# A change to a kernel

A Trainium2 kernel in raw Bass. Each change is traced through the code before it is run; then its result is given, and at the end why.

## The inputs

From the reference program:

~~~python
D_MODEL = 1024
BATCH = 1
SEQ = 512
DEPTH = 1
CHUNK = 64
N_META = 16
META_PAD = (CHUNK - N_META % CHUNK) % CHUNK
RMS_EPS = 1e-6
GLA_HEADS = 4
GLA_DK = D_MODEL // 8
GLA_DV = D_MODEL // 4
GLA_GATE_RANK = 16
GLA_GATE_NORM = 16.0
GLA_QK = GLA_HEADS * GLA_DK
GLA_VW = GLA_HEADS * GLA_DV
SSD_D_INNER = 2 * D_MODEL
SSD_HEADDIM = 64
SSD_HEADS = SSD_D_INNER // SSD_HEADDIM
SSD_GROUPS = 4
SSD_HPG = SSD_HEADS // SSD_GROUPS
SSD_STATE = 128
SSD_CONV = 4
SSD_BC = SSD_GROUPS * SSD_STATE
SSD_XBC = SSD_D_INNER + 2 * SSD_BC
PEER_HEADS = 8
PEER_N_KEYS = 128
PEER_N_EXPERTS = PEER_N_KEYS * PEER_N_KEYS
PEER_KEY_DIM = 256
PEER_HALF = PEER_KEY_DIM // 2
PEER_TOPK = 16
PEER_BLOCK = 256
IN_SPLITS = (GLA_QK, GLA_QK, GLA_VW, GLA_VW, GLA_GATE_RANK, SSD_D_INNER, SSD_XBC, SSD_HEADS, D_MODEL, D_MODEL)
IN_WIDTH = GLA_QK * 2 + GLA_VW * 2 + GLA_GATE_RANK + SSD_D_INNER + SSD_XBC + SSD_HEADS + 2 * D_MODEL
MIX_W = D_MODEL
HEAD_DIM = 64
ATTN_W = MIX_W // 2
def setup_inputs(seed=0):
    out = dict(first_inputs(seed))
    for name, value in second_inputs(seed + 1).items():
        if name != "x":
            out[name + "_2"] = value
    return out
def setup_inputs(seed=0):
    import zlib
    import numpy as np
    out = dict(_drawn_inputs(seed))
    spreads = {}
    factors = {'attn_sinks_2': 5.375,
     'mix_post_norm_2': 3.501,
     'ffn_pre_norm_2': 3.547,
     'conv_b_2': 6.953,
     'ffn_post_norm_2': 4.627}
    for name, (base, spread) in spreads.items():
        noise = np.random.default_rng([zlib.crc32(name.encode()), seed]).standard_normal(out[name].shape)
        drawn = base * np.exp(spread * noise) if base else spread * noise
        out[name] = __import__('jax').numpy.asarray(drawn.astype(out[name].dtype))
    for name, factor in factors.items():
        out[name] = (out[name] * factor).astype(out[name].dtype)
    return out
~~~

## The kernel

This version passes the check below. Parts that the changes do not touch are left out, as marked.

~~~python
from contextlib import ExitStack
import numpy as np
import concourse.bass as bass
from concourse import mybir
F32 = mybir.dt.float32
F32R = mybir.dt.float32r
U32 = mybir.dt.uint32
ALU = mybir.AluOpType
ACT = mybir.ActivationFunctionType
AX = mybir.AxisListType.X
P = 128
D = 1024
KD = D // P
SEQ = 512
META = 16
L = META + SEQ
NB = SEQ // P
# ... lines 18 to 25 left out
A_HEADS, A_HD, KV_HEADS = 8, 64, 2
R_HEADS = 4
# ... lines 28 to 38 left out
CONST_AT, CONST2_AT = places(CONST_W), places(CONST2_W)
# ... lines 40 to 58 left out
    rot = np.zeros((P, P))
# ... lines 60 to 77 left out
        self.banks = ctx.enter_context(nc.psum_tensor("banks", [P, 8, 512], F32))
        self.consts = ctx.enter_context(nc.sbuf_tensor("consts", [P, CONST_N], F32))
        self.consts2 = None
# ... lines 81 to 87 left out
            def _(sp):
                for s in self.in_use:
                    sp.sem_clear(s)
# ... lines 91 to 93 left out
    def const(self, name):
        if name in CONST2_AT:
            a, b = CONST2_AT[name]
            return self.consts2[:, a:b]
        a, b = CONST_AT[name]
        return self.consts[:, a:b]
# ... lines 100 to 103 left out
        def _(sp):
            for to, source in pairs:
                sp.dma_start(to, source).then_inc(loaded, 16)
            sp.wait_ge(loaded, 16 * len(pairs))
# ... lines 108 to 111 left out
        def _(sp):
            sp.dma_start(to, source).then_inc(stored, 16)
            sp.wait_ge(stored, 16)
def norm_phase(k, name, src, dst, weight, groups, tiles, n, add=None):
# ... lines 116 to 118 left out
    squared, square_used, summed, root, recip, scaled = k.sems(name, "squared square_used summed root recip scaled")
    with ExitStack() as ctx:
        sq = ctx.enter_context(nc.sbuf_tensor(f"{name}_sq", [P, 2, n], F32))
        std = ctx.enter_context(nc.sbuf_tensor(f"{name}_std", [P, 2, n], F32))
        rstd = ctx.enter_context(nc.sbuf_tensor(f"{name}_rstd", [P, 2, n], F32))
        eps = ctx.enter_context(nc.sbuf_tensor(f"{name}_eps", [P, 1], F32))
        ones = k.const("ones")
        inv = 1.0 / (tiles * P)
# ... lines 127 to 179 left out
    nc.tensor.matmul(to, w[0], x[0], start=start, stop=False)
    nc.tensor.matmul(to, w[0], x[1], start=False, stop=False)
    return nc.tensor.matmul(to, w[1], x[0], start=False, stop=stop)
# ... lines 183 to 188 left out
        def _(act):
            for t in range(tiles):
                nc.scalar.activation(high[:, t, :], src[:, t, :], ACT.Copy).then_inc(high_done, 1)
        @block.vector
        def _(dve):
            for t in range(tiles):
                dve.wait_ge(high_done, t + 1)
                nc.vector.tensor_tensor(low[:, t, :], src[:, t, :], high[:, t, :].bitcast(F32), ALU.subtract).then_inc(low_done, 1)
# ... lines 197 to 212 left out
        def sb(nm, shape, dt=F32):
            return ctx.enter_context(nc.sbuf_tensor(f"{name}_{nm}", shape, dt))
# ... lines 215 to 233 left out
            def _(pool):
                split_source(pool, nc.gpsimd.tensor_tensor, range(1, kt, 3), x_low_pool)
            @block.sync
            def _(sp):
                with sp.Fori(0, mt // U) as g:
                    for r in range(U):
                        sp.wait_ge(low_done, g * U + (r + 1))
                        sp.dma_start(raw[:, r % raws, :],
                                     w_dram[bass.ds(g * U + r, 1), :, at:at + kt * P].rearrange("a p n -> (a p) n")
                                     ).then_inc(w_in[r % raws], 16)
# ... lines 244 to 248 left out
                        nc.tensor.transpose(turn[:, c * P:(c + 1) * P], source[:, c, 0:P], k.const("ident"))
# ... lines 250 to 291 left out
                def turn(g, first):
                    for r in range(U):
                        split(dve, g, r)
                        if r:
                            finish_tile(dve, g, r - 1)
                        elif not first:
                            finish_tile(dve, g - 1, U - 1)
# ... lines 299 to 361 left out
    SC = GLA_DK ** -0.5
# ... lines 363 to 368 left out
        def sb(n, shape):
            return ctx.enter_context(nc.sbuf_tensor(f"{name}_{n}", shape, F32))
# ... lines 371 to 379 left out
        att, attm = sb("att", [P, NB, P]), sb("attm", [META, META])
        S = sb("S", [P, 8, GLA_DV])
        B = k.banks
        ident, tri = k.const("ident"), k.const("tri16")
# ... lines 384 to 393 left out
            def _(sp):
                with sp.Fori(0, GLA_HEADS) as h:
                    sp.wait_ge(v_done, h + 1)
                    for to, source, arrived in ((raw[:, 0, :], wq, q_in), (raw[:, 1, :], wk, k_in),
                                                (raw[:, 2:4, :].rearrange("p c n -> p (c n)"), wv, v_in)):
                        sp.dma_start(to, source[bass.ds(h, 1)].rearrange("a p n -> (a p) n")).then_inc(arrived, 16)
            @block.gpsimd
            def _(pool):
                with pool.Fori(0, GLA_HEADS) as h:
                    pool.wait_ge(gate_done, h + 1)
                    nc.gpsimd.tensor_copy(gate_h[:], gate_w[:, bass.ds(h * P, P)]).then_inc(head_gate, 1)
# ... lines 405 to 552 left out
    B = k.banks
# ... lines 554 to 558 left out
        def sb(nm):
            return ctx.enter_context(nc.sbuf_tensor(f"{name}_{nm}", [P, n], F32))
# ... lines 561 to 619 left out
                nc.tensor.matmul(B[0:META, 1, m], k.const("ones")[0:META, 0:META], a[0:META, m], start=True, stop=True)
                for half in range(2):
                    nc.tensor.matmul(B[:, 2 + half, 0:nx], k.const(f"half{half}"), a[:, 0:nx], start=True, stop=True)
                nc.tensor.matmul(B[:, 4, 0:SSD_HEADS], k.const("ones")[0:META, :], a[0:META, m], start=True, stop=True
                                 ).then_inc(sums, 1)
def ssd_phase(k, name, hn, w_xbc, conv, skip, dt, acum, e_acum, to_end, e_total, e_total_m, y, spare):
    nc = k.nc
    B = k.banks
# ... lines 628 to 632 left out
     diff, absd, seg, m_ready, kv_done, decayed, state, inter_scaled, y_done, y_tok, y_turned, y_out, passed, passed_pool) = k.sems(
# ... lines 634 to 636 left out
        def sb(n, shape):
            return ctx.enter_context(nc.sbuf_tensor(f"{name}_{n}", shape, F32))
# ... lines 639 to 646 left out
        S, decay = sb("S", [P, 4, H * HD]), sb("decay", [P, H * HD])
        yt = sb("yt", [P, 2, H * HD])
        ident = k.const("ident")
# ... lines 650 to 923 left out
    B = k.banks
# ... lines 925 to 933 left out
        def sb(nm, shape, dt=F32):
            return ctx.enter_context(nc.sbuf_tensor(f"{name}_{nm}", shape, dt))
        raw = sb("raw", [P, RING, KD * P])
        high, low = sb("high", [P, 2, KD * P], F32R), sb("low", [P, 2, KD * P], F32R)
        eps, std, by_token, r_all = sb("eps", [P, 1]), sb("std", [P, NB]), sb("by_token", [P, NB]), sb("r_all", [P, SEQ])
        with nc.Block() as block:
            @block.sync
            def _(sp):
                for m in range(TILES):
                    if m >= RING:
                        sp.wait_ge(low_done, m - RING + 1)
                    sp.dma_start(raw[:, m % RING, :], w_q[m]).then_inc(w_in[m % RING], 16)
# ... lines 946 to 960 left out
                            last = nc.tensor.matmul(B[:, BUF, b:b + 1], total[:, b * P:(b + 1) * P], k.const("ones")[:, 0:1],
                                                    start=True, stop=True)
# ... lines 963 to 971 left out
                    last = nc.tensor.transpose(turned[:, c * P:(c + 1) * P], normed[:, c, 0:P], k.const("ident"))
# ... lines 973 to 1049 left out
        def _(sp):
            for to, source in pairs:
                sp.dma_start(to, source).then_inc(begun, 16)
# ... lines 1053 to 1063 left out
    B = k.banks
# ... lines 1065 to 1083 left out
        def sb(n, shape, dt=F32):
            return ctx.enter_context(nc.sbuf_tensor(f"{name}_{n}", shape, dt))
# ... lines 1086 to 1091 left out
        picked, total = sb("picked", [P, 3, H * TOPK]), sb("total", [P, H])
# ... lines 1093 to 1169 left out
                        last = nc.tensor.transpose(B[:, 4, j * P:(j + 1) * P], picked[:, j, :], k.const("ident"))
# ... lines 1171 to 1191 left out
                        nc.tensor.matmul(iota, k.const("ident"), k.const("iota"), start=True, stop=True)
                        nc.tensor.matmul(iota16, k.const("ident"), k.const("iota16"), start=True, stop=True).then_inc(tables, 1)
# ... lines 1194 to 1219 left out
                    last = nc.tensor.transpose(B[:, c, 0:P], sparse[:, c * P:(c + 1) * P], k.const("ident"))
# ... lines 1221 to 1232 left out
                def copy_out(n):
                    act.wait_ge(spread_done, n + 1)
                    half = n // GROUPS
                    if n % GROUPS == 0 and half:
                        act.wait_ge(w_stored, 16 * STORES * half)
                    i = (n % GROUPS) * PER
                    nc.scalar.activation(out[:, :, i:i + PER], B[:, 2 + n % 2, :].rearrange("p (t n) -> p n t", t=PER), ACT.Copy
                                         ).then_inc(copied, 1)
# ... lines 1241 to 1476 left out
def ssd_out_phase(k, name, w_z, w_up, w_gb, x, y, pair, norm_weight, mixed):
    nc = k.nc
    B = k.banks
# ... lines 1480 to 1494 left out
    with ExitStack() as ctx:
        def sb(nm, shape, dt=F32):
            return ctx.enter_context(nc.sbuf_tensor(f"{name}_{nm}", shape, dt))
        raw = sb("raw", [P, RING, KD * P])
        high, low = sb("high", [P, 2, KD * P], F32R), sb("low", [P, 2, KD * P], F32R)
        silu, sq, std = sb("silu", [P, 2, SEQ]), sb("sq", [P, 4, SEQ]), sb("std", [P, SEQ])
        eps = sb("eps", [P, 1])
        with nc.Block() as block:
            @block.sync
            def _(sp):
                for m in range(END):
                    if m >= RING:
                        sp.wait_ge(low_done, m - RING + 1)
                    sp.dma_start(raw[:, m % RING, :], sources[m]).then_inc(w_in[m % RING], 16)
# ... lines 1509 to 1529 left out
                        nc.tensor.matmul(B[:, BUF + g % 2, :], k.const("ones"), sq[:, 0, :], start=True, stop=True
                                         ).then_inc(square_sum, 1)
# ... lines 1532 to 1579 left out
            def _(dve):
# ... lines 1581 to 1584 left out
                def gate(m):
# ... lines 1586 to 1598 left out
                def scale(t):
                    dve.wait_ge(recip, t // 4 + 1)
                    dve.wait_ge(gated, t + 1)
                    nc.vector.scalar_tensor_tensor(y[:, t, :], y[:, t, :], norm_weight[:, t:t + 1], std[:], ALU.mult, ALU.mult
                                                   ).then_inc(scaled, 1)
# ... lines 1604 to 1630 left out
def gla_out_phase(k, name, w_gout, w_up, w_ga, w_out, x, o, pair, norm_weight, mixed, h):
    nc = k.nc
    B = k.banks
# ... lines 1634 to 1642 left out
    with ExitStack() as ctx:
        def sb(nm, shape, dt=F32):
            return ctx.enter_context(nc.sbuf_tensor(f"{name}_{nm}", shape, dt))
        raw = sb("raw", [P, RING, KD * P])
        high, low = sb("high", [P, 2, KD * P], F32R), sb("low", [P, 2, KD * P], F32R)
        gates, sq, std = sb("gates", [P, 2, SEQ]), sb("sq", [P, KD, SEQ]), sb("std", [P, GLA_HEADS, SEQ])
        eps = sb("eps", [P, 1])
        with nc.Block() as block:
            @block.sync
            def _(sp):
                for m in range(END):
                    if m >= RING:
                        sp.wait_ge(low_done, m - RING + 1)
                    sp.dma_start(raw[:, m % RING, :], sources[m]).then_inc(w_in[m % RING], 16)
# ... lines 1657 to 1675 left out
                            nc.tensor.matmul(B[:, BUF + g, :], k.const("ones"), sq[:, 2 * g, :], start=True, stop=True
                                             ).then_inc(square_sum, 1)
# ... lines 1678 to 1733 left out
            def _(dve):
# ... lines 1735 to 1738 left out
                def gate(m):
# ... lines 1740 to 1745 left out
                def scale(t):
                    dve.wait_ge(recip, t // 2 + 1)
                    dve.wait_ge(gated, min(t + 1, KD))
                    nc.vector.scalar_tensor_tensor(o[:, t, :], o[:, t, :], norm_weight[:, t:t + 1], std[:, t // 2, :], ALU.mult,
                                                   ALU.mult).then_inc(scaled, 1)
# ... lines 1751 to 1754 left out
                def mix(c):
                    dve.wait_ge(psum_read, GA + c + 1)
                    nc.vector.tensor_tensor(gates[:, c % 2, :], gates[:, c % 2, :], o[:, c, :], ALU.mult).then_inc(gate_out, 1)
                    dve.wait_ge(gate_out, c + 1)
                    nc.vector.tensor_tensor(mixed[:, c, :], mixed[:, c, :], gates[:, c % 2, :], ALU.add).then_inc(mixed_sum, 1)
# ... lines 1760 to 1792 left out
def mixer_in_phase(k, name, h, first_norm, second_norm, w_qkg, w_kv, pair, raw, qkg, key, value, loads):
    nc = k.nc
    B = k.banks
    QKG, KEY, VA = 2 * KD, 2 * KD, 2 * KD + 1
    BUF, SLOTS = 5, 4
# ... lines 1798 to 1801 left out
     square_sum, root, recip, spread, spread_out, evicted, scaled, silu_done, values_out, loaded) = k.sems(
# ... lines 1803 to 1807 left out
    with ExitStack() as ctx:
        def sb(nm, shape, dt=F32):
            return ctx.enter_context(nc.sbuf_tensor(f"{name}_{nm}", shape, dt))
        high, low = sb("high", [P, 4, KD, P], F32R), sb("low", [P, 4, KD, P], F32R)
        sq, total = sb("sq", [P, SLOTS, SEQ]), sb("total", [P, 2, SEQ])
        eps, gain, both, square_gain = sb("eps", [P, 2]), sb("gain", [P, KD]), sb("both", [P, KD]), sb("square_gain", [P, KD])
        r_both = sb("r_both", [P, SEQ])
        std, by_token = sb("std", [P, 2, NB]), sb("by_token", [P, 2, NB])
        with nc.Block() as block:
# ... lines 1817 to 1881 left out
            def _(act):
# ... lines 1883 to 1894 left out
                def root_of(i):
                    act.wait_ge(square_sum, i + 1)
                    nc.scalar.activation(std[:, i, :], B[:, 5, i * NB:(i + 1) * NB], ACT.Sqrt, bias=eps[:, 1 - i:2 - i],
                                         scale=1.0 / D).then_inc(root, 1)
# ... lines 1899 to 1929 left out
                for j, banks in ((0, (3, 4)), (1, (0, 1))):
                    act.wait_ge(product, VA + 2 + j)
                    for b in range(NB):
                        at = P + 2 * P * j
                        nc.scalar.activation(value[:, b, at:at + 2 * P], B[:, banks[b // 2], (b % 2) * 2 * P:(b % 2 + 1) * 2 * P],
                                             ACT.Copy, scale=by_token[:, 0, b:b + 1]).then_inc(values_out, 1)
            @block.vector
            def _(dve):
# ... lines 1938 to 1945 left out
                def add_square(i, c):
                    dve.wait_ge((squared, plain_squared)[i], c + 1)
# ... lines 1948 to 1951 left out
                def invert(i):
                    dve.wait_ge(root, i + 1)
                    nc.vector.reciprocal(by_token[:, i, :], std[:, i, :]).then_inc(recip, 1)
# ... lines 1955 to 1962 left out
                def scale(c):
                    if c == 0:
                        dve.wait_ge(spread, 2)
                    nc.vector.scalar_tensor_tensor(h[:, c, :], h[:, c, :], first_norm[:, c:c + 1], B[:, 7, :], ALU.mult, ALU.mult
                                                   ).then_inc(scaled, 1)
                nc.vector.memset(eps[:, 0:1], EPS).then_inc(eps_set, 1)
                nc.vector.memset(eps[:, 1:2], EPS * EPS).then_inc(eps_set, 1)
# ... lines 1970 to 1986 left out
                for m in range(4, QKG + 5):
# ... lines 1988 to 1990 left out
                        for c in (2 * (m - 4), 2 * (m - 4) + 1):
                            if c:
                                add_square(1, c)
                    if m == 11:
                        invert(1)
                    evict(m - 4)
                    if m >= 13:
                        scale(m - 13)
                weight_low(QKG + 5)
def token_mixers_phase(k, name, q, key, value, sinks, out, rq, rkey, gate, rout):
    nc = k.nc
    B = k.banks
    SC, R_SC = A_HD ** -0.5, P ** -0.5
    (q_tile, scored, masked, max_done, exp_done, inv, normed, turned, turned_out, o_done, o_out, sunk) = k.sems(
        name, "q_tile scored masked max_done exp_done inv normed turned turned_out o_done o_out sunk")
    (rotated, cosd, sind, pair, outer, inner_done, att_ready, kz_turned, kz_copied, kv_done, state, v_head, ro_done, ro_out,
     mean_done, centred, squared, var_done, root, r_inv, r_normed, final) = k.sems(
        name, "rotated cosd sind pair outer inner_done att_ready kz_turned kz_copied kv_done state v_head ro_done ro_out "
              "mean_done centred squared var_done root r_inv r_normed final")
    UNITS = [(kv, b) for b in range(NB) for kv in range(KV_HEADS)]
    N = len(UNITS)
    assert R_HEADS == A_HEADS // KV_HEADS
# ... lines 2013 to 2024 stand in the diff
        cos, sin, ones = k.const("cos"), k.const("sin"), k.const("ones")
        blocks = "p (b n) -> p b n"
        def width(b):
            return 2 * P if b else P
        def head(a, h):
            return a[:, bass.ds(h, 1), :].rearrange("p a n -> p (a n)")
        def table(name, h):
            a, _ = CONST2_AT[name]
            return k.consts2[:, bass.ds(h * P + a, P)].unsqueeze(1).to_broadcast([P, NB, P])
# ... lines 2034 to 2225 stand in the diff
    BUF, SLOTS = 4, 4
    FIRST_WEIGHTS = {2: 0, 4: 1}
    (eps_set, x_high, x_low, high_done, low_done, product, copied, squared, added, square_sum, root, recip, spread) = k.sems(
        name, "eps_set x_high x_low high_done low_done product copied squared added square_sum root recip spread")
    w_in = k.sems(name, " ".join(f"w_in{r}" for r in range(RING)))
    with ExitStack() as ctx:
        def sb(nm, shape, dt=F32):
            return ctx.enter_context(nc.sbuf_tensor(f"{name}_{nm}", shape, dt))
        raw = sb("raw", [P, RING, KD * P])
        high, low = sb("high", [P, 2, KD * P], F32R), sb("low", [P, 2, KD * P], F32R)
        sq, total = sb("sq", [P, SLOTS, SEQ]), sb("total", [P, SEQ])
        eps, std, by_token = sb("eps", [P, 1]), sb("std", [P, NB]), sb("by_token", [P, NB])
        with nc.Block() as block:
            @block.sync
            def _(sp):
                for m in range(KD):
                    if m >= RING:
                        sp.wait_ge(low_done, m - RING + 1)
                    sp.dma_start(raw[:, m % RING, :], w_out[m]).then_inc(w_in[m % RING], 16)
            @block.tensor
            def _(pe):
                for m in range(KD):
                    pe.wait_ge(low_done, m + 1)
                    if m >= BUF:
                        pe.wait_ge(squared, m - BUF + 1)
                    for c in range(KD):
                        if m == 0:
                            pe.wait_ge(x_low, c + 1)
                        last = product3(nc, B[:, m % BUF, :], [a[:, m % 2, c * P:(c + 1) * P] for a in (high, low)],
                                        [a[:, c, :] for a in pair], c == 0, c == KD - 1)
                    last.then_inc(product, 1)
                pe.wait_ge(added, KD - 1)
                for b in range(NB):
                    last = nc.tensor.matmul(B[:, BUF, b:b + 1], total[:, b * P:(b + 1) * P], k.const("ones")[:, 0:1],
# ... lines 2260 to 2262 left out
                for b in range(NB):
                    last = nc.tensor.matmul(spread_bank[:, b * P:(b + 1) * P], by_token[:, b:b + 1].to_broadcast([P, P]),
                                            k.const("ident"), start=True, stop=True)
                last.then_inc(spread, 1)
            @block.scalar
            def _(act):
# ... lines 2269 to 2273 left out
                def evict(m):
# ... lines 2275 to 2277 left out
                    nc.scalar.activation(x3[:, m, :], B[:, m % BUF, :], ACT.Copy, scale=post_norm[:, m:m + 1]).then_inc(copied, 1)
                    nc.scalar.activation(total[:] if m == 0 else sq[:, m % SLOTS, :], B[:, m % BUF, :], ACT.Square
                                         ).then_inc(squared, 1)
                for c in range(KD):
                    nc.scalar.activation(pair[0][:, c, :], mix[:, c, :], ACT.Copy).then_inc(x_high, 1)
# ... lines 2283 to 2290 left out
                nc.scalar.activation(std[:], B[:, BUF, 0:NB], ACT.Sqrt, bias=eps[:, 0:1], scale=1.0 / D).then_inc(root, 1)
            @block.vector
            def _(dve):
# ... lines 2294 to 2297 left out
                nc.vector.memset(eps[:], EPS).then_inc(eps_set, 1)
# ... lines 2299 to 2314 left out
def feed_forward_phase(k, name, x2, x3, post_bank, pre_norm, out_norm, pair, w_up, taps, y, w_down, out):
    nc = k.nc
    B = k.banks
    UP, CHUNKS = 2 * FT, 3
    WEIGHTS = UP + CHUNKS * KD
    BUF, SLOTS, LAG = 5, 4, 4
# ... lines 2321 to 2333 left out
    def width(m):
        return KD * P if m < UP or (m - UP) % CHUNKS < 2 else FT * P - 2 * KD * P
    sources = [w_up[m] for m in range(UP)] + [w_down[m, :, j * KD * P:j * KD * P + width(UP + j)]
                                              for m in range(KD) for j in range(CHUNKS)]
    with ExitStack() as ctx:
        def sb(nm, shape, dt=F32):
            return ctx.enter_context(nc.sbuf_tensor(f"{name}_{nm}", shape, dt))
# ... lines 2341 to 2343 left out
        eps, std, by_token = sb("eps", [P, 1]), sb("std", [P, 2, NB]), sb("by_token", [P, 2, NB])
        total = ge[:, 0, :]
# ... lines 2346 to 2366 left out
                        last = nc.tensor.matmul(bank[:, b:b + 1], total[:, b * P:(b + 1) * P], k.const("ones")[:, 0:1],
                                                start=True, stop=True)
# ... lines 2369 to 2541 left out
            def _(pool):
                pool.wait_ge(assembled, KD)
                for c in POOL_ADDS:
                    pool.wait_ge(out_scaled, c + 1)
                    nc.gpsimd.tensor_tensor(x2[:, c, :], x2[:, c, :], x3[:, c, :], ALU.add).then_inc(out_ready_pool, 1)
def tiled(w, width=P):
# ... lines 2548 to 2591 left out
    both = np.concatenate([np.concatenate([np.arange(f * P, f * P + P), D_FF + np.arange(f * P, f * P + P)]) for f in range(FT)])
# ... lines 2593 to 2598 left out
def pair_of(nc, ctx, name, tiles, n):
    return [ctx.enter_context(nc.sbuf_tensor(f"{name}_{part}", [P, tiles, n], F32R)) for part in ("high", "low")]
def first_mixer(k, d, h, ln_ffn, ln_final, mix_pre):
    nc = k.nc
    with ExitStack() as ctx:
        def sb(n, shape):
            return ctx.enter_context(nc.sbuf_tensor(n, shape, F32))
# ... lines 2606 to 2609 left out
        with ExitStack() as scan:
            def sb2(n, shape):
                return scan.enter_context(nc.sbuf_tensor(n, shape, F32))
# ... lines 2613 to 2640 left out
        pair = pair_of(nc, ctx, "mixer", KD, SEQ)
        gla_out_phase(k, "gla_out", d["w_gout"], d["w_up_gla"], d["w_ga"], d["w_out"], x, o_x, pair, gla_norm, mixed_x,
                      h[:, :, META:L])
def first_experts(k, d, hx, ln_ffn):
    nc = k.nc
    with ExitStack() as ctx:
        def sb(n, shape):
            return ctx.enter_context(nc.sbuf_tensor(n, shape, F32))
# ... lines 2649 to 2654 left out
        normed = shared[:, n0:n0 + KD * SEQ].rearrange("p (c n) -> p c n", n=SEQ)
        sq = shared[:, n0 + KD * SEQ:n0 + (KD + 4) * SEQ].rearrange("p (c n) -> p c n", n=SEQ)
# ... lines 2657 to 2670 left out
def second_block(k, d, x2, ln_final, mix_pre, out):
    nc = k.nc
    with ExitStack() as ctx:
        def sb(n, shape):
            return ctx.enter_context(nc.sbuf_tensor(n, shape, F32))
# ... lines 2676 to 2678 left out
        with ExitStack() as inner:
# ... lines 2680 to 2682 left out
            pair = pair_of(nc, inner, "mixer2", KD, SEQ)
            mix = sb2("mix2", [P, KD, SEQ])
            qkg = sb2("qkg", [P, 16, SEQ])
            key, value = sb2("key", [P, SEQ]), sb2("value", [P, NB, 5 * P])
# ... lines 2687 to 2694 left out
        pair = pair_of(nc, ctx, "ffn", KD, SEQ)
# ... lines 2696 to 2719 left out
~~~

## The check

Each version is built for the chip and then run in the instruction-level simulator with its race detector on. The run must end, and the outputs must be finite and agree with the reference within bounds. A version can fail by a data race, a semaphore race, a deadlock, NaN or inf, wrong values, a read of memory that it has not written, or a refusal by the build. The simulator fills memory that was never written with NaN and refuses most reads of bytes that still belong to an earlier tile. The race detector takes semaphore waits and drains, with what follows from them, as order. Queue order serves between TensorE's matmuls and transposes, except in the row-tile case below; on another engine it does not order a compute instruction's write after an earlier compute instruction's read, whatever the distance. It also counts as data races, when nothing orders them, two engines on one PSUM bank and 32-partition quadrant, reads included; two matmuls from different row tiles of one tiling mode into one bank and quadrant; and two Pool instructions in which different Q7 cores both read or both write the same 16 partitions, the cores being counted from each operand's start partition. A wait on an engine's compute instruction covers its earlier compute instructions. Most reads of SBUF or PSUM bytes last written under another tensor's name are refused, padding included.

## Change 1, to the kernel above

~~~diff
--- before.py
+++ after.py
@@ -2013,12 +2013,11 @@
     with ExitStack() as ctx:
         def sb(n, shape):
             return ctx.enter_context(nc.sbuf_tensor(f"{name}_{n}", shape, F32))
-        qt = sb("qt", [P, SEQ])
         sc, pr, pt = sb("sc", [P, 2, 1 + 2 * P]), sb("pr", [P, 2, 1 + 2 * P]), sb("pt", [P, 2, 2 * P])
         nmax, total, rinv = sb("nmax", [P, N]), sb("total", [P, N]), sb("rinv", [P, N])
         tc, ts = sb("tc", [P, 2, SEQ]), sb("ts", [P, 2, SEQ])
         qp, kp, qx, kz = (sb(n, [P, SEQ]) for n in ("qp", "kp", "qx", "kz"))
-        att, kzt, vh = sb("att", [P, SEQ]), sb("kzt", [P, SEQ]), sb("vh", [P, NB, P])
+        att, kzt = sb("att", [P, SEQ]), sb("kzt", [P, SEQ])
         S = sb("S", [P, NB, P])
         o, cent, sq, std, eps = sb("o", [P, SEQ]), sb("cent", [P, SEQ]), sb("sq", [P, SEQ]), sb("std", [P, SEQ]), sb("eps", [P, 1])
         band, ident = k.const("band"), k.const("ident")
@@ -2034,192 +2033,195 @@
         def block(b):
             return slice(b * P, (b + 1) * P)
         with nc.Block() as program:
-            @program.gpsimd
-            def _(pool):
-                with pool.Fori(0, R_HEADS) as t:
-                    pool.wait_ge(scored, t * N + 1)
-                    nc.gpsimd.tensor_copy(qt[:], head(q, t)).then_inc(q_tile, 1)
-                    pool.wait_ge(final, t + 1)
-                    nc.gpsimd.tensor_copy(vh[:], value[:, :, bass.ds(t * P + P, P)]).then_inc(v_head, 1)
             @program.tensor
             def _(pe):
-                pe.sem_inc(scored, 1)
-                with pe.Fori(0, R_HEADS) as t:
-                    def scores(u):
-                        kv, b = UNITS[u]
-                        r = slice(kv * A_HD, kv * A_HD + A_HD)
-                        pe.wait_ge(masked, t * N + u + 1)
-                        nc.tensor.matmul(B[:, u % 2, 0:width(b)], qt[r, block(b)],
-                                         key[r, max(b - 1, 0) * P:(b + 1) * P], start=True, stop=True).then_inc(scored, 1)
-                    def turn(u):
-                        kv, b = UNITS[u]
-                        pe.wait_ge(normed, t * N + u + 1)
-                        if u >= 2:
-                            pe.wait_ge(turned_out, t * N + u - 1)
-                        for j in range(width(b) // P):
-                            last = nc.tensor.transpose(B[:, 2 + u % 2, block(j)], pr[:, u % 2, 1 + j * P:1 + (j + 1) * P], ident)
-                        last.then_inc(turned, 1)
-                    def mix(u):
-                        kv, b = UNITS[u]
-                        pe.wait_ge(turned_out, t * N + u + 1)
-                        if u < 1:
-                            pe.wait_ge(o_out, t + 1)
-                        n = width(b) // P
-                        for j in range(n):
-                            last = nc.tensor.matmul(B[kv * A_HD:kv * A_HD + A_HD, 4, block(b)],
-                                                    value[:, b - n + 1 + j, kv * A_HD:kv * A_HD + A_HD],
-                                                    pt[:, u % 2, block(j)], start=(j == 0), stop=(j == n - 1))
-                        last.then_inc(o_done, 1)
-                    def ret_rotate():
-                        pe.wait_ge(root, t + 1)
-                        nc.tensor.matmul(B[:, 5, :], k.const("rot"), head(rq, t), start=True, stop=True)
-                        nc.tensor.matmul(B[:, 6, :], k.const("rot"), head(rkey, t), start=True, stop=True).then_inc(rotated, 1)
-                    def ret_inner():
-                        pe.wait_ge(pair, t * 2 + 2)
-                        for b in range(NB):
-                            last = nc.tensor.matmul(B[:, 7, block(b)], kp[:, block(b)], qp[:, block(b)], start=True, stop=True)
-                        last.then_inc(inner_done, 1)
-                        pe.wait_ge(outer, t * 2 + 2)
-                        for b in range(NB):
-                            last = nc.tensor.transpose(B[:, 5, block(b)], kz[:, block(b)], ident)
-                        last.then_inc(kz_turned, 1)
-                    def ret_keys_values():
-                        pe.wait_ge(kz_copied, t + 1)
-                        pe.wait_ge(v_head, t + 1)
-                        for b in range(NB - 1):
-                            last = nc.tensor.matmul(B[:, 6, block(b)], kzt[:, block(b)], vh[:, b, :], start=True, stop=True)
-                        last.then_inc(kv_done, 1)
-                    def ret_out():
-                        pe.wait_ge(att_ready, t + 1)
-                        for b in range(NB):
-                            last = nc.tensor.matmul(B[:, 7, block(b)], vh[:, b, :], att[:, block(b)], start=True, stop=(b == 0))
-                            if b:
-                                pe.wait_ge(state, t * 3 + b)
-                                last = nc.tensor.matmul(B[:, 7, block(b)], S[:, b, :], qx[:, block(b)], start=False, stop=True)
-                        last.then_inc(ro_done, 1)
-                    def ret_mean():
-                        pe.wait_ge(ro_out, t + 1)
-                        nc.tensor.matmul(B[:, 5, :], ones, o[:], start=True, stop=True).then_inc(mean_done, 1)
-                    def ret_variance():
-                        pe.wait_ge(squared, t + 1)
-                        nc.tensor.matmul(B[:, 6, :], ones, sq[:], start=True, stop=True).then_inc(var_done, 1)
-                    between = {0: ret_inner, 2: ret_keys_values, 3: ret_out, 4: ret_mean, 5: ret_variance}
-                    ret_rotate()
-                    pe.wait_ge(q_tile, t + 1)
-                    scores(0)
-                    scores(1)
-                    for u in range(N):
-                        turn(u)
-                        if u + 2 < N:
-                            scores(u + 2)
-                        if u:
-                            mix(u - 1)
-                        if u in between:
-                            between[u]()
-                    mix(N - 1)
+                def scores(g):
+                    t, (kv, b) = g // N, UNITS[g % N]
+                    r = slice(kv * A_HD, kv * A_HD + A_HD)
+                    if g >= 2:
+                        pe.wait_ge(masked, g - 1)
+                    nc.tensor.matmul(B[:, g % 2, 0:width(b)], q[r, t, block(b)], key[r, max(b - 1, 0) * P:(b + 1) * P],
+                                     start=True, stop=True).then_inc(scored, 1)
+                def turn(g):
+                    _, b = UNITS[g % N]
+                    pe.wait_ge(normed, g + 1)
+                    if g >= 2:
+                        pe.wait_ge(turned_out, g - 1)
+                    for j in range(width(b) // P):
+                        last = nc.tensor.transpose(B[:, 2 + g % 2, block(j)], pr[:, g % 2, 1 + j * P:1 + (j + 1) * P], ident)
+                    last.then_inc(turned, 1)
+                def mix(g):
+                    t, (kv, b) = g // N, UNITS[g % N]
+                    pe.wait_ge(turned_out, g + 1)
+                    if t and g % N in (0, N // 2):
+                        pe.wait_ge(o_out, 2 * t - 1 + (g % N) // (N // 2))
+                    n = width(b) // P
+                    for j in range(n):
+                        last = nc.tensor.matmul(B[kv * A_HD:kv * A_HD + A_HD, 4, block(b)],
+                                                value[:, b - n + 1 + j, kv * A_HD:kv * A_HD + A_HD],
+                                                pt[:, g % 2, block(j)], start=(j == 0), stop=(j == n - 1))
+                    last.then_inc(o_done, 1)
+                def ret_values(t, b):
+                    return value[:, b, P + t * P:P + (t + 1) * P]
+                def ret_rotate(t):
+                    if t:
+                        pe.wait_ge(root, t)
+                    nc.tensor.matmul(B[:, 5, :], k.const("rot"), head(rq, t), start=True, stop=True)
+                    nc.tensor.matmul(B[:, 6, :], k.const("rot"), head(rkey, t), start=True, stop=True).then_inc(rotated, 1)
+                def ret_inner(t):
+                    pe.wait_ge(pair, t * 2 + 2)
+                    for b in range(NB):
+                        last = nc.tensor.matmul(B[:, 7, block(b)], kp[:, block(b)], qp[:, block(b)], start=True, stop=True)
+                    last.then_inc(inner_done, 1)
+                    pe.wait_ge(outer, t * 2 + 2)
+                    for b in range(NB):
+                        last = nc.tensor.transpose(B[:, 5, block(b)], kz[:, block(b)], ident)
+                    last.then_inc(kz_turned, 1)
+                def ret_keys_values(t):
+                    pe.wait_ge(kz_copied, t + 1)
+                    for b in range(NB - 1):
+                        last = nc.tensor.matmul(B[:, 6, block(b)], kzt[:, block(b)], ret_values(t, b), start=True, stop=True)
+                    last.then_inc(kv_done, 1)
+                def ret_out(t):
+                    pe.wait_ge(att_ready, t + 1)
+                    for b in range(NB):
+                        last = nc.tensor.matmul(B[:, 7, block(b)], ret_values(t, b), att[:, block(b)], start=True, stop=(b == 0))
+                        if b:
+                            pe.wait_ge(state, t * 3 + b)
+                            last = nc.tensor.matmul(B[:, 7, block(b)], S[:, b, :], qx[:, block(b)], start=False, stop=True)
+                    last.then_inc(ro_done, 1)
+                def ret_mean(t):
+                    pe.wait_ge(ro_out, t + 1)
+                    nc.tensor.matmul(B[:, 5, :], ones, o[:], start=True, stop=True).then_inc(mean_done, 1)
+                def ret_variance(t):
+                    pe.wait_ge(squared, t + 1)
+                    nc.tensor.matmul(B[:, 6, :], ones, sq[:], start=True, stop=True).then_inc(var_done, 1)
+                between = {0: ret_rotate, 2: ret_inner, 3: ret_keys_values, 4: ret_out, 5: ret_mean, 6: ret_variance}
+                scores(0)
+                scores(1)
+                for g in range(R_HEADS * N):
+                    turn(g)
+                    if g + 2 < R_HEADS * N:
+                        scores(g + 2)
+                    if g:
+                        mix(g - 1)
+                    if g % N in between:
+                        between[g % N](g // N)
+                mix(R_HEADS * N - 1)
             @program.vector
             def _(dve):
-                dve.sem_inc(masked, 2)
                 nc.vector.memset(eps[:], EPS).then_inc(final, 1)
-                with dve.Fori(0, R_HEADS) as t:
-                    def scale(u):
-                        dve.wait_ge(exp_done, t * N + u + 1)
-                        nc.vector.reciprocal(rinv[:, u:u + 1], total[:, u:u + 1]).then_inc(inv, 1)
-                        dve.wait_ge(inv, t * N + u + 1)
-                        n = 1 + width(UNITS[u][1])
-                        nc.vector.tensor_scalar(pr[:, u % 2, 0:n], pr[:, u % 2, 0:n], rinv[:, u:u + 1], None, ALU.mult
-                                                ).then_inc(normed, 1)
-                    def ret_rotate():
-                        for i, (x, s) in enumerate(((rq, 1.0), (rkey, R_SC))):
-                            nc.vector.scalar_tensor_tensor(tc[:, i, :], head(x, t), s, cos, ALU.mult, ALU.mult).then_inc(cosd, 1)
-                        dve.wait_ge(rotated, t + 1)
-                        for i, s in enumerate((1.0, R_SC)):
-                            nc.vector.scalar_tensor_tensor(ts[:, i, :], B[:, 5 + i, :], s, sin, ALU.mult, ALU.mult).then_inc(sind, 1)
-                        dve.wait_ge(cosd, t * 2 + 2)
-                        dve.wait_ge(sind, t * 2 + 2)
-                        for i, to in enumerate((qp, kp)):
-                            nc.vector.tensor_tensor(to[:], tc[:, i, :], ts[:, i, :], ALU.add).then_inc(pair, 1)
-                        dve.wait_ge(pair, t * 2 + 2)
-                        for to, x, by in ((kz, kp, "zeta"), (qx, qp, "xi")):
-                            nc.vector.tensor_tensor(to[:].rearrange(blocks, b=NB), x[:].rearrange(blocks, b=NB), table(by, t), ALU.mult
-                                                    ).then_inc(outer, 1)
-                    def ret_inner():
-                        dve.wait_ge(inner_done, t + 1)
-                        nc.vector.tensor_tensor(att[:].rearrange(blocks, b=NB), B[:, 7, :].rearrange(blocks, b=NB),
-                                                table("dintra", t), ALU.mult).then_inc(att_ready, 1)
-                    def ret_states():
-                        dve.wait_ge(kv_done, t + 1)
-                        nc.vector.tensor_copy(S[:, 1, :], B[:, 6, 0:P]).then_inc(state, 1)
-                        for b in (2, 3):
-                            dve.wait_ge(state, t * 3 + b - 1)
-                            decay = k.consts2[:, bass.ds(t + CONST2_AT["decay"][0], 1)]
-                            nc.vector.scalar_tensor_tensor(S[:, b, :], S[:, b - 1, :], decay, B[:, 6, block(b - 1)],
-                                                           ALU.mult, ALU.add).then_inc(state, 1)
-                    def ret_centre():
-                        dve.wait_ge(mean_done, t + 1)
-                        nc.vector.scalar_tensor_tensor(cent[:], B[:, 5, :], -1.0 / P, o[:], ALU.mult, ALU.add).then_inc(centred, 1)
-                    def ret_finish():
-                        dve.wait_ge(root, t + 2)
-                        nc.vector.reciprocal(std[:], std[:]).then_inc(r_inv, 1)
-                        dve.wait_ge(r_inv, t + 1)
-                        nc.vector.tensor_tensor(cent[:], cent[:], std[:], ALU.mult).then_inc(r_normed, 1)
-                        dve.wait_ge(r_normed, t + 1)
-                        nc.vector.tensor_tensor(head(rout, t), cent[:], head(gate, t), ALU.mult).then_inc(final, 1)
-                    after = {0: ret_rotate, 2: ret_inner, 4: ret_states, 6: ret_centre}
-                    for u, (kv, b) in enumerate(UNITS):
-                        n = width(b)
-                        if u >= 2:
-                            scale(u - 2)
-                        nc.vector.tensor_copy(sc[:, u % 2, 0:1], sinks[:, bass.ds(t + 4 * kv, 1)]).then_inc(sunk, 1)
-                        dve.wait_ge(scored, t * N + u + 2)
-                        nc.vector.scalar_tensor_tensor(sc[:, u % 2, 1:1 + n], B[:, u % 2, 0:n], SC, band[:, 2 * P - n:2 * P],
-                                                       ALU.mult, ALU.add).then_inc(masked, 1)
-                        dve.wait_ge(sunk, t * N + u + 1)
-                        dve.wait_ge(masked, t * N + u + 3)
-                        nc.vector.tensor_reduce(nmax[:, u:u + 1], sc[:, u % 2, 0:1 + n], AX, ALU.max, negate=True
-                                                ).then_inc(max_done, 1)
-                        if u in after:
-                            after[u]()
-                    scale(N - 2)
-                    scale(N - 1)
-                    ret_finish()
+                def scale(t, u):
+                    dve.wait_ge(exp_done, t * N + u + 1)
+                    nc.vector.reciprocal(rinv[:, u:u + 1], total[:, u:u + 1]).then_inc(inv, 1)
+                    dve.wait_ge(inv, t * N + u + 1)
+                    n = 1 + width(UNITS[u][1])
+                    nc.vector.tensor_scalar(pr[:, u % 2, 0:n], pr[:, u % 2, 0:n], rinv[:, u:u + 1], None, ALU.mult
+                                            ).then_inc(normed, 1)
+                def ret_rotate(t):
+                    for i, (x, s) in enumerate(((rq, 1.0), (rkey, R_SC))):
+                        nc.vector.scalar_tensor_tensor(tc[:, i, :], head(x, t), s, cos, ALU.mult, ALU.mult).then_inc(cosd, 1)
+                    dve.wait_ge(rotated, t + 1)
+                    for i, s in enumerate((1.0, R_SC)):
+                        nc.vector.scalar_tensor_tensor(ts[:, i, :], B[:, 5 + i, :], s, sin, ALU.mult, ALU.mult).then_inc(sind, 1)
+                    dve.wait_ge(cosd, t * 2 + 2)
+                    dve.wait_ge(sind, t * 2 + 2)
+                    for i, to in enumerate((qp, kp)):
+                        nc.vector.tensor_tensor(to[:], tc[:, i, :], ts[:, i, :], ALU.add).then_inc(pair, 1)
+                    dve.wait_ge(pair, t * 2 + 2)
+                    for to, x, by in ((kz, kp, "zeta"), (qx, qp, "xi")):
+                        nc.vector.tensor_tensor(to[:].rearrange(blocks, b=NB), x[:].rearrange(blocks, b=NB), table(by, t), ALU.mult
+                                                ).then_inc(outer, 1)
+                def ret_inner(t):
+                    dve.wait_ge(inner_done, t + 1)
+                    nc.vector.tensor_tensor(att[:].rearrange(blocks, b=NB), B[:, 7, :].rearrange(blocks, b=NB),
+                                            table("dintra", t), ALU.mult).then_inc(att_ready, 1)
+                def ret_states(t):
+                    dve.wait_ge(kv_done, t + 1)
+                    nc.vector.tensor_copy(S[:, 1, :], B[:, 6, 0:P]).then_inc(state, 1)
+                    for b in (2, 3):
+                        dve.wait_ge(state, t * 3 + b - 1)
+                        decay = k.consts2[:, bass.ds(t + CONST2_AT["decay"][0], 1)]
+                        nc.vector.scalar_tensor_tensor(S[:, b, :], S[:, b - 1, :], decay, B[:, 6, block(b - 1)],
+                                                       ALU.mult, ALU.add).then_inc(state, 1)
+                def ret_centre(t):
+                    dve.wait_ge(mean_done, t + 1)
+                    nc.vector.scalar_tensor_tensor(cent[:], B[:, 5, :], -1.0 / P, o[:], ALU.mult, ALU.add).then_inc(centred, 1)
+                def ret_finish(t):
+                    dve.wait_ge(root, t + 1)
+                    nc.vector.reciprocal(std[:], std[:]).then_inc(r_inv, 1)
+                    dve.wait_ge(r_inv, t + 1)
+                    nc.vector.tensor_tensor(cent[:], cent[:], std[:], ALU.mult).then_inc(r_normed, 1)
+                    dve.wait_ge(r_normed, t + 1)
+                    nc.vector.tensor_tensor(head(rout, t), cent[:], head(gate, t), ALU.mult).then_inc(final, 1)
+                after = {2: ret_rotate, 4: ret_inner, 5: ret_states, 7: ret_centre}
+                for g in range(R_HEADS * N):
+                    t, u = divmod(g, N)
+                    kv, b = UNITS[u]
+                    n = width(b)
+                    if g >= 2:
+                        scale((g - 2) // N, (g - 2) % N)
+                    nc.vector.tensor_copy(sc[:, u % 2, 0:1], sinks[:, t + 4 * kv:t + 4 * kv + 1]).then_inc(sunk, 1)
+                    dve.wait_ge(scored, g + 1)
+                    nc.vector.scalar_tensor_tensor(sc[:, u % 2, 1:1 + n], B[:, u % 2, 0:n], SC, band[:, 2 * P - n:2 * P],
+                                                   ALU.mult, ALU.add).then_inc(masked, 1)
+                    dve.wait_ge(sunk, g + 1)
+                    dve.wait_ge(masked, g + 1)
+                    nc.vector.tensor_reduce(nmax[:, u:u + 1], sc[:, u % 2, 0:1 + n], AX, ALU.max, negate=True
+                                            ).then_inc(max_done, 1)
+                    if u in after:
+                        after[u](t)
+                    if u == 1 and t:
+                        ret_finish(t - 1)
+                scale(R_HEADS - 1, N - 2)
+                scale(R_HEADS - 1, N - 1)
+                ret_finish(R_HEADS - 1)
             @program.scalar
             def _(act):
-                act.sem_inc(o_out, 1)
-                act.sem_inc(root, 1)
-                with act.Fori(0, R_HEADS) as t:
-                    def copy_turned(u):
-                        n = width(UNITS[u][1])
-                        act.wait_ge(turned, t * N + u + 1)
-                        if u >= 2:
-                            act.wait_ge(o_done, t * N + u - 1)
-                        nc.scalar.activation(pt[:, u % 2, 0:n], B[:, 2 + u % 2, 0:n], ACT.Copy).then_inc(turned_out, 1)
-                    def ret_keys():
-                        act.wait_ge(kz_turned, t + 1)
-                        nc.scalar.activation(kzt[:], B[:, 5, :], ACT.Copy).then_inc(kz_copied, 1)
-                    def ret_out():
-                        act.wait_ge(ro_done, t + 1)
-                        nc.scalar.activation(o[:], B[:, 7, :], ACT.Copy).then_inc(ro_out, 1)
-                    def ret_square():
-                        act.wait_ge(centred, t + 1)
-                        nc.scalar.activation(sq[:], cent[:], ACT.Square).then_inc(squared, 1)
-                    def ret_root():
-                        act.wait_ge(var_done, t + 1)
-                        nc.scalar.activation(std[:], B[:, 6, :], ACT.Sqrt, bias=eps[:, 0:1], scale=1.0 / P).then_inc(root, 1)
-                    after = {2: ret_keys, 5: ret_out, 6: ret_square, 7: ret_root}
-                    for u, (kv, b) in enumerate(UNITS):
-                        n = 1 + width(b)
-                        if u >= 2:
-                            copy_turned(u - 2)
-                        act.wait_ge(max_done, t * N + u + 1)
-                        nc.scalar.activation(pr[:, u % 2, 0:n], sc[:, u % 2, 0:n], ACT.Exp, bias=nmax[:, u:u + 1],
-                                             accum_out=total[:, u:u + 1]).then_inc(exp_done, 1)
-                        if u in after:
-                            after[u]()
-                    copy_turned(N - 2)
-                    copy_turned(N - 1)
-                    act.wait_ge(o_done, t * N + N)
-                    nc.scalar.activation(head(out, t), B[:, 4, :], ACT.Copy).then_inc(o_out, 1)
+                act.wait_ge(final, 1)
+                def copy_turned(g):
+                    n = width(UNITS[g % N][1])
+                    act.wait_ge(turned, g + 1)
+                    if g >= 2:
+                        act.wait_ge(o_done, g - 1)
+                    nc.scalar.activation(pt[:, g % 2, 0:n], B[:, 2 + g % 2, 0:n], ACT.Copy).then_inc(turned_out, 1)
+                def copy_out(t, part):
+                    half = slice(part * SEQ // 2, (part + 1) * SEQ // 2)
+                    act.wait_ge(o_done, t * N + (part + 1) * N // 2)
+                    nc.scalar.activation(out[:, t, half], B[:, 4, half], ACT.Copy).then_inc(o_out, 1)
+                def ret_keys(t):
+                    act.wait_ge(kz_turned, t + 1)
+                    nc.scalar.activation(kzt[:], B[:, 5, :], ACT.Copy).then_inc(kz_copied, 1)
+                def ret_out(t):
+                    act.wait_ge(ro_done, t + 1)
+                    nc.scalar.activation(o[:], B[:, 7, :], ACT.Copy).then_inc(ro_out, 1)
+                def ret_square(t):
+                    act.wait_ge(centred, t + 1)
+                    nc.scalar.activation(sq[:], cent[:], ACT.Square).then_inc(squared, 1)
+                def ret_root(t):
+                    act.wait_ge(var_done, t + 1)
+                    nc.scalar.activation(std[:], B[:, 6, :], ACT.Sqrt, bias=eps[:, 0:1], scale=1.0 / P).then_inc(root, 1)
+                after = {4: ret_keys, 6: ret_out, 7: ret_square}
+                for g in range(R_HEADS * N):
+                    t, u = divmod(g, N)
+                    n = 1 + width(UNITS[u][1])
+                    if g >= 2:
+                        copy_turned(g - 2)
+                    act.wait_ge(max_done, g + 1)
+                    nc.scalar.activation(pr[:, u % 2, 0:n], sc[:, u % 2, 0:n], ACT.Exp, bias=nmax[:, u:u + 1],
+                                         accum_out=total[:, u:u + 1]).then_inc(exp_done, 1)
+                    if u in after:
+                        after[u](t)
+                    if t and u == 0:
+                        ret_root(t - 1)
+                    if t and u == 3:
+                        copy_out(t - 1, 1)
+                    if u == 7:
+                        copy_out(t, 0)
+                copy_turned(R_HEADS * N - 2)
+                copy_turned(R_HEADS * N - 1)
+                ret_root(R_HEADS - 1)
+                copy_out(R_HEADS - 1, 1)
 def mixer_out_phase(k, name, w_out, mix, pair, post_norm, x3, spread_bank):
     nc = k.nc
     B = k.banks
~~~

### Trace

1. The hunks in order.
- Allocation: `qt` and `vh` are dropped, so SBUF shrinks.
- The GpSimd program is removed. With it go its `q_tile` and `v_head` increments and its waits on `scored` and `final`.
- TensorE: `Fori` over t becomes a Python loop over g = 0..31. The seed `sem_inc(scored, 1)` goes. `scores` reads `q[r, t, ...]`, the retention products read `value` directly, and bank 4 waits on `o_out` at units 0 and 4. The `between` table moves to 0, 2, 3, 4, 5, 6.
- VectorE: the seed on `masked` goes, `after` becomes 2, 4, 5, 7, and `ret_finish(t-1)` runs at u = 1 of the next head.
- ScalarE: the seeds go, `act.wait_ge(final, 1)` is added, `ret_root` moves to the next head's u = 0, and the copy of bank 4 to `out` splits into `copy_out(t, 0)` at u = 7 and `copy_out(t-1, 1)` at u = 3.

2. Constants. N = 8. UNITS in order are (0,0), (1,0), (0,1), (1,1), (0,2), (1,2), (0,3), (1,3). Units 0 to 3 fill columns 0:256 of bank 4 and units 4 to 7 fill 256:512. kv = 0 lands on partitions 0–63 and kv = 1 on 64–127.

3. Do the unseeded counts still protect the score banks? `scores(g)` waits `masked, g - 1`. The previous user of bank g%2 is unit g-2, whose mask is increment g-1. For g = 2 that is masked ≥ 1, for g = 31 masked ≥ 30. The reader waits `scored, g + 1`. Closed by `pe.wait_ge(masked, g - 1)`. kv equals g%2, so the two row halves write different banks.

4. `pr`, `pt` and banks 2 and 3. `turn(g)` waits `normed, g + 1` and `turned_out, g - 1`, which frees bank 2+g%2. The Exp at g overwrites `pr[:, g%2]` after `copy_turned(g - 2)` on ScalarE waited `turned, g - 1`, so the transposes of unit g-2 have read it. `pt` is rewritten after `act.wait_ge(o_done, g - 1)`, that is, after mix of unit g-2. At g = 31: o_done ≥ 30. These agree.

5. The removed waits. `qt` was a copy of `head(q, t)`, and `q[r, t, block(b)]` names the same elements. `vh` was `value[:, :, t*P + P ...]`, and `ret_values` gives `P + t * P`, the same columns. Both are fp32 SBUF operands written before this phase, and the phase does not write them. The removed waits protected only the dropped copies.

6. Is there a cycle in the first head? PE g = 0: `turn(0)` needs normed 1, from VectorE at g = 2 before its `scored` wait of 3; PE then issues `scores(2)` and `ret_rotate(0)`, which VectorE's `ret_rotate` at u = 2 needs. PE g = 2 issues `ret_inner`, which needs pair 2 and outer 2 from that u = 2. ScalarE u = 4 needs kz_turned from PE g = 2. PE g = 3 needs kz_copied 1 from ScalarE g = 4, which needs max_done 5 and so scored 5, issued in PE g = 2. VectorE u = 5 takes kv_done from PE g = 3. PE g = 4 needs att_ready and state 1 to 3. ScalarE u = 6 takes ro_done; PE g = 5 takes ro_out; VectorE u = 7 takes mean_done; ScalarE u = 7 takes centred. PE g = 6 takes squared 1. Each producer stands earlier than its consumer's blocker, so the first head advances.

7. The head boundary. ScalarE g = 8 `ret_root(0)` waits var_done 1 from PE g = 6. PE g = 8 `ret_rotate(1)` waits root 1. VectorE g = 9 `ret_finish(0)` waits root 1. PE's mix(8), issued at g = 9, waits o_out 1 from `copy_out(0, 0)` at ScalarE g = 7. mix(12), issued at PE g = 13, waits o_out 2 from `copy_out(0, 1)` at ScalarE g = 11, whose own wait is o_done 8, met by mix(7) in PE g = 8. No cycle appears. For t = 3 the waits are o_out 5 and 6, and the counts match.

8. Now bank 4 at `copy_out(0, 0)`. It reads `B[:, 4, 0:256]`, all four quadrants, after `act.wait_ge(o_done, 4)`. The columns are complete. Which TensorE writes to bank 4 may still be due? Units 4 to 7 write `B[kv * A_HD:..., 4, block(b)]`, columns 256:512 of the same bank.
- mix(4) is issued in PE g = 5 before `ret_mean(0)`. mean_done → `ret_centre` → centred → `ret_square` at ScalarE u = 7 precedes the copy. So mix(4) is ordered before it.
- mix(5) is issued in PE g = 6, after mean_done, so that chain does not cover it.

9. Could something else hold mix(5) before or after the copy? Its path is `turn(6)` (normed 7, turned_out 5), `scores(8)` (masked 7) and `pe.wait_ge(turned_out, 6)`. turned_out 6 comes from `copy_turned(5)`, at the start of ScalarE g = 7, before the copy. normed 7 comes from `scale(0, 6)` on VectorE at g = 8, needing exp_done 7 from ScalarE g = 6, plus `ret_centre` before it. Its `o_out` wait is skipped: t = 0. So mix(5) need not wait for the copy. The copy waits o_done 4, and mix(5) is increment 6. So the copy need not wait for mix(5).

10. Is the timing close? Once centred fires, ScalarE runs one 512-wide Square and then the copy, while VectorE does a short reciprocal and scale, and PE does two transposes, one score matmul and then mix(5) on partitions 64–127. The two run side by side with no edge. The Trainium skill's page on PSUM (Partial Sum Buffer) says a TensorE write and a ScalarE read in one bank × quadrant collide even at disjoint columns, so splitting by columns does not separate them.

11. The second half. `copy_out(0, 1)` at ScalarE g = 11 reads columns 256:512 of bank 4 after o_done 8. mix(9), unit 1 of head 1, waits only turned_out 10, given by `copy_turned(9)` earlier in that same ScalarE trip; the o_out waits apply only to units 0 and 4. So mix(9) writes columns 0:128 of bank 4 on partitions 64–127 with no order against this copy: the same conflict. The earlier code copied the whole bank after o_done t*8+8 and held the next head's first mix on `o_out`, so no write was due during the copy.

12. Other shared places. `eps` is covered by `act.wait_ge(final, 1)`. `std` is rewritten by `ret_root(t)` only after var_done of t, behind VectorE's `ret_centre(t)`, which follows `ret_finish(t-1)`. Bank 5 goes kz copy → ro_out → mean; bank 6 goes states → att/ro chain → variance → root. These hold.

13. Weighing: nothing stops the run before head 0's u = 7, and there bank 4 is read by ScalarE with mix(5) unordered. It recurs every head in both halves. Values would probably be right, since the columns differ, so the forecast is a PSUM bank conflict reported as a data race.

Verdict before the run: it fails with a data race (chance of passing: 4 in 100).

### Result

The version failed with a data race.

~~~text
PsumBankConflict: PSUM bank conflict (core 0): PE WRITE(banks) and the earlier Activation READ(banks) both use PSUM bank 4, partitions 64-95, and nothing orders them: the earlier instruction is Activation instruction #1286 and engine PE is only synchronized with Activation instructions through #1283.
Prior Instruction I-17547 : ACT Activation wait:S[mixers_o_done]>=4 out=[dt.float32@mix2_set:[[4096, 128], [1, 256]]] in=[dt.float32@banks_set+2048:[[4096, 128], [1, 256]], 0, 1, 0] func=ActivationFunctionType.Copy  update:S[mixers_o_out]++1
Current Instruction I-16752 :  PE Matmult wait:S[mixers_turned_out]>=6 out=[dt.float32@banks_set+264448:[[4096, 64], [1, 128]]] in=[dt.float32@mixers_pt_set+256:[[512, 128], [1, 128]], dt.float32@value_set+704:[[2560, 128], [1, 64]]] start_tensor_calc=True stop_tensor_calc=False tile_size=(128, 64) tile_position=(0, 64) 
~~~

## Trying a fix

Steps 8 and 9 found it: the Activation read waiting `mixers_o_done` ≥ 4 is `copy_out(0, 0)`; the PE write waiting `mixers_turned_out` ≥ 6 is `mix(5)`, bank 4, partitions 64-95. Step 11's copy has the same slip. Halves must be split by `kv` partitions, not columns.

~~~diff
--- before.py
+++ after.py
@@ -2054,6 +2054,6 @@
                     t, (kv, b) = g // N, UNITS[g % N]
                     pe.wait_ge(turned_out, g + 1)
-                    if t and g % N in (0, N // 2):
-                        pe.wait_ge(o_out, 2 * t - 1 + (g % N) // (N // 2))
+                    if t and g % N in (0, 1):
+                        pe.wait_ge(o_out, 2 * t - 1 + g % N)
                     n = width(b) // P
                     for j in range(n):
@@ -2187,7 +2187,7 @@
                     nc.scalar.activation(pt[:, g % 2, 0:n], B[:, 2 + g % 2, 0:n], ACT.Copy).then_inc(turned_out, 1)
                 def copy_out(t, part):
-                    half = slice(part * SEQ // 2, (part + 1) * SEQ // 2)
-                    act.wait_ge(o_done, t * N + (part + 1) * N // 2)
-                    nc.scalar.activation(out[:, t, half], B[:, 4, half], ACT.Copy).then_inc(o_out, 1)
+                    rows = slice(part * A_HD, (part + 1) * A_HD)
+                    act.wait_ge(o_done, t * N + N - 1 + part)
+                    nc.scalar.activation(out[rows, t, :], B[rows, 4, :], ACT.Copy).then_inc(o_out, 1)
                 def ret_keys(t):
                     act.wait_ge(kz_turned, t + 1)
@@ -2217,9 +2217,10 @@
                     if t and u == 3:
                         copy_out(t - 1, 1)
-                    if u == 7:
-                        copy_out(t, 0)
+                    if t and u == 2:
+                        copy_out(t - 1, 0)
                 copy_turned(R_HEADS * N - 2)
                 copy_turned(R_HEADS * N - 1)
                 ret_root(R_HEADS - 1)
+                copy_out(R_HEADS - 1, 0)
                 copy_out(R_HEADS - 1, 1)
 def mixer_out_phase(k, name, w_out, mix, pair, post_norm, x3, spread_bank):
~~~

Each copy reads two quadrants after the last mix of its `kv`, at `o_done` 8t+7 or 8t+8; units 0 and 1 of the next head wait for `o_out` 2t+1 and 2t+2. The other `kv` writes only other quadrants. Deadlock is the new risk: the copies at u = 2 and u = 3 need only `scores(8t+10)` and `scores(8t+11)`, which TensorE issues before the held mixes. A second hidden race is the remaining doubt. Chance of passing: 90 in 100.

The patched version passed the check.

The pass bears out the cause and both `o_out` waits; no hunk was tested alone, and the patched version was not run on a chip. The patch cures the fault and gives up the copy at u = 7 of its own head.

"Halves must be split" is too strong: one whole-bank copy with the next mix held would serve. "need only" is false: the copies also wait `o_done` and follow `copy_turned`.

## Why change 1 failed

The rule that decides is the bank × quadrant one, in the check and on the Trainium skill's PSUM page, which measures TensorE-write against ScalarE-read as an error with wrong read data. A chip is exposed too; whether the two overlap in this kernel's timing is not run. Before the change the copy waited `t * N + N`, and `o_out` held the next head's first mix.

The trace in hindsight. Steps 8 and 9 decided it: they name the very pair in the message.

Step 13 is false in "It recurs every head in both halves": the last head's `copy_out(R_HEADS - 1, 1)` waits `o_done` 32, with no later mix, so the second half conflicts for three heads only. Its "Values would probably be right, since the columns differ" does not hold for a chip either: the page measures wrong read data at disjoint columns.

Step 11's second fault follows from the code, but the failing run stopped earlier, so it did not show there. Step 11 names only `mix(9)`; `mix(8)`, which waits `turned_out` 9 and `o_out` 1, is unordered against that copy too. In the patched version `mix(9)` waits `o_out` 2, the increment of the copy of its own partitions, while `mix(8)` writes partitions 0–63, which that copy does not read. The first result settles that column splitting does not separate the accesses, and the second that a split by partitions with these waits passes the check.

To carry over. When a change moves or splits the read of a PSUM bank, list every matmul that writes that bank in a quadrant the read covers, whatever its columns, those of the next round included, and check that waits, direct or through a chain, order each one before or after the read.
